# A change to a kernel

A Trainium2 kernel in raw Bass for eight cores. Each change is traced through the code before it is run; then its result is given, and at the end why.

## The inputs

From the reference program:

~~~python
D_MODEL = 1024
BATCH = 16
SEQ = 256
DEPTH = 2
DEC_BATCH = 4
DEC_SEQ = 1024
PAST_LEN = 512
GRID_W = 64
MIX_WIDTH = 1024
MLA_HEADS = 4
NOPE_DIM = 128
ROPE_DIM = 64
V_DIM = 128
QK_DIM = NOPE_DIM + ROPE_DIM
MLA_WIDTH = MLA_HEADS * V_DIM
Q_LORA = 384
KV_LORA = 256
POOL_GROUPS = 4
POOL_GROUP_DIM = 64
POOL_WIDTH = POOL_GROUPS * POOL_GROUP_DIM
POOL_WINDOWS = (2, 4, 8, 16)
CONV_WIDTH = 256
CONV_K = 3
IN_SPLITS = (Q_LORA, KV_LORA, ROPE_DIM, MLA_WIDTH, POOL_WIDTH, POOL_WIDTH,
             CONV_WIDTH, CONV_WIDTH, CONV_WIDTH, CONV_WIDTH)
IN_WIDTH = sum(IN_SPLITS)
ROPE_BASE = 10000.0
AXIS_DIM = ROPE_DIM // 2
Q_BLOCK = 128
ATTN_SCALE = QK_DIM ** -0.5
EPS = 1e-6
def setup_inputs(seed: int = 0) -> dict:
    key = jax.random.key(seed)
    ks = jax.random.split(key, 24)
    f32 = jnp.float32
    nrm = lambda k, s, sc: jax.random.normal(k, s, f32) * sc
    gain = lambda k, s: 1.0 + 0.1 * jax.random.normal(k, s, f32)
    return {
        "x_prompt": nrm(ks[0], (BATCH, SEQ, D_MODEL), 1.0),
        "x_sample": nrm(ks[1], (DEC_BATCH, DEC_SEQ, D_MODEL), 1.0),
        "cache_ckv": nrm(ks[2], (DEC_BATCH, DEPTH, PAST_LEN, KV_LORA), 1.0),
        "cache_krope": nrm(ks[3], (DEC_BATCH, DEPTH, PAST_LEN, ROPE_DIM), 1.0),
        "c": nrm(ks[4], (DEC_BATCH, D_MODEL), 1.0),
        "c_ctx": nrm(ks[5], (D_MODEL,), 1.0),
        "w_mod": nrm(ks[6], (DEPTH, D_MODEL, 3 * D_MODEL), 0.5 * D_MODEL ** -0.5),
        "b_mod": nrm(ks[7], (DEPTH, 3 * D_MODEL), 0.02),
        "g_norm": gain(ks[8], (DEPTH, D_MODEL)),
        "w_in": nrm(ks[9], (DEPTH, D_MODEL, IN_WIDTH), D_MODEL ** -0.5),
        "g_q": gain(ks[10], (DEPTH, Q_LORA)),
        "w_uq": nrm(ks[11], (DEPTH, Q_LORA, MLA_HEADS * QK_DIM), Q_LORA ** -0.5),
        "g_kv": gain(ks[12], (DEPTH, KV_LORA)),
        "w_ukv": nrm(ks[13], (DEPTH, KV_LORA, MLA_HEADS * (NOPE_DIM + V_DIM)), KV_LORA ** -0.5),
        "pool_w": nrm(ks[14], (DEPTH, POOL_GROUPS, POOL_GROUP_DIM, POOL_GROUP_DIM), POOL_GROUP_DIM ** -0.5),
        "pool_s": gain(ks[15], (DEPTH, POOL_WIDTH)),
        "conv_w": nrm(ks[16], (DEPTH, CONV_K, CONV_WIDTH), CONV_K ** -0.5),
        "w_out": nrm(ks[17], (DEPTH, MIX_WIDTH, D_MODEL), MIX_WIDTH ** -0.5),
        "g_final": gain(ks[18], (D_MODEL,)),
    }
~~~

## The kernel

This version passes the check below. Parts that the changes do not touch are left out, as marked.

~~~python
import contextlib
import numpy as np
import concourse.bass as bass
import concourse.mybir as mybir
from concourse.bass_utils import run_bass_kernel_spmd
F32 = mybir.dt.float32
BF = mybir.dt.bfloat16
AF = mybir.ActivationFunctionType
ALU = mybir.AluOpType
D = 1024
T = 1024
NKEY = 1536
# ... lines 13 to 29 left out
CONST_B = ("g_qT", "g_kvT", "pool_sT", "conv_wT", "g_finalT", "convfix")
RING_ORDER = {0: (1, 2, 0), 1: (0, 1, 2)}
GATE_ROW = {"gm": 0, "gp": 4, "gc": 6}
W_CONV, W_SQ, W_PX, W_CKV, W_KR, W_RS, W_ROPE, W_ALL = 0, 3088, 5648, 6672, 8720, 9744, 11792, 12816
# ... lines 34 to 46 left out
def stage_steps(l):
# ... lines 48 to 65 left out
        h, half = i // 4, i // 2 % 2
# ... lines 67 to 71 left out
    conv = []
    n = 0
    for li in (3, 4, 5):
        if l == 0:
            steps.append(("bias", (li,)))
        for kind, idx, _ in WIN_LOADS[li][2]:
            for half in range(2):
                if kind == "cc" and idx == 1 and half == 0:
                    steps += conv
                    conv = []
                steps.append(("win", kind, idx, half))
                if kind == "cb" and half == 1:
                    conv += [("conv", idx, k) for k in range(7)]
                for _ in range(1 + n % 2):
                    if prep:
                        steps.append(prep.pop(0))
                    if conv:
                        steps.append(conv.pop(0))
# ... lines 90 to 92 left out
    for kt in range(12):
        steps.append(("v", kt))
        if conv:
            steps.append(conv.pop(0))
        if late and kt > 0:
            steps.append(late.pop(0))
    steps += late + conv
    pieces = mod_pieces(l)
    out, n, due = [], 0, 0
    for s in steps:
        out.append(s)
        if s[0] in ("win", "px"):
            n += 1
            if n > 26:
                due += 4
            if due >= 8 and pieces:
                due -= 8
                out.append(("mod",) + pieces.pop(0))
    return out + [("mod",) + p for p in pieces]
def unit(u):
    return u // 16, u // 4 % 4, (u // 16) * 4 + u % 4
def pool_terms(j, g):
    terms = [(j, 128 * ((0 if j == 0 else 4 if j == 7 else 8 if j % 2 == 0 else 12) + g), 0, 128)]
    if j > 0:
        terms.append((j - 1, 2048 + 8 * ((8 if (j - 1) in (1, 3, 5) else 0) + g), 0, 8))
    if j < 7:
        terms.append((j + 1, 2048 + 8 * ((12 if j in (1, 3, 5) else 4) + g), 120, 8))
    return terms
class Marks:
    def __init__(self, known, sems):
        self.known, self.sems = known, sems
        self.made, self.count, self.passed = {}, {}, {}
    def sig(self, sem, *names, by=1):
        self.count[sem] = self.count.get(sem, 0) + by
        for n in names:
            self.made[n] = (sem, self.count[sem])
        return self.sems[sem] if self.known else self.sems["any"]
    def at(self, eng, *names):
        if not self.known:
            return [(self.sems["any"], 1)]
        best = {}
        for n in names:
            if n is not None:
                sem, v = self.known[n]
                best[sem] = max(best.get(sem, 0), v)
        out = []
        for sem, v in best.items():
            if self.passed.get((eng, sem), 0) < v:
                self.passed[(eng, sem)] = v
                out.append((self.sems[sem], v))
        return out
class Banks:
    def __init__(self):
        self.of, self.held, self.turn = {}, {}, 0
    def take(self, tile, n=8, bank=None):
        if bank is None:
            bank = self.turn % n
            self.turn += 1
        before = self.held.get(bank)
        self.held[bank] = tile
        self.of[tile] = bank
        return bank, (None if before is None else ("free", before))
def build_once(known, names):
    nc = bass.Bass("TRN2", target_bir_lowering=False)
    dr = {}
    def din(name, shape):
        dr[name] = nc.dram_tensor(name, list(shape), F32, kind="ExternalInput").ap()
    def dout(name, shape):
# ... lines 161 to 167 stand in the diff
    din("pool_sT", (128, DEPTH, 2)); din("conv_wT", (128, DEPTH, 2, 3)); din("w_out", (DEPTH, 2, 128, 4096))
    din("g_finalT", (128, 8))
    dout("yT", (D, T)); dout("ckvT_out", (DEPTH, 256, T)); dout("krT_out", (DEPTH, 64, T))
    with contextlib.ExitStack() as stack:
        def sb(name, shape, dt):
            return stack.enter_context(nc.sbuf_tensor(name, list(shape), dt))
        xT = sb("xT_s", (128, 8, T), F32)
        hT = sb("hT", (128, 8, T), BF)
        mixT = sb("mixT", (128, 8, T), BF)
        ring = [sb("ring%d" % i, (128, 4096), BF) for i in range(3)]
        work = sb("work", (128, W_ALL), F32)
        knT = [sb("knT%d" % i, (128, NKEY), BF) for i in range(4)]
        qnT = [sb("qnT%d" % i, (128, T), BF) for i in range(4)]
        qrT = [sb("qrT%d" % i, (128, T), BF) for i in range(4)]
        krall = sb("krall", (128, NKEY), BF)
        ckvall = sb("ckvall", (128, 2, NKEY), BF)
        poolA = sb("poolA_s", (128, 2176), BF)
        pwpad = [sb("pwpad%d" % i, (128, 4, 128), BF) for i in range(DEPTH)]
        cs = sb("cs_s", (128, T), F32)
        wq = sb("wq", (128, 3, 1024), BF)
# ... lines 188 to 194 stand in the diff
            ("cvec", (128, 8)), ("b_modT", (128, DEPTH, 24)), ("g_normT", (128, DEPTH, 8)),
            ("g_qT", (128, DEPTH, 3)), ("g_kvT", (128, DEPTH, 2)), ("pool_sT", (128, DEPTH, 2)),
            ("conv_wT", (128, DEPTH, 2, 3)), ("g_finalT", (128, 8)), ("convfix", (128, 1)))}
        small["cs"] = cs
        gqs = sb("gqs", (128, DEPTH, 3), F32)
        scb = sb("scb", (128, 8), BF)
        nwb = sb("nwb", (128, DEPTH, 2, 2), F32)
        b1 = sb("b1", (128, 8), F32)
        shiftb = sb("shiftb", (128, 8), BF)
        bias = sb("bias", (128, len(BIAS)), F32)
        modT = sb("modT", (128, DEPTH, 24), F32)
        gs = sb("gs", (128, DEPTH, 8), F32)
# ... lines 207 to 214 stand in the diff
        zT = work[:, W_CONV + 2048:W_CONV + 2048 + 1026]
        sqs = work[:, W_SQ:W_SQ + 2560].bitcast(BF).rearrange("p (a b) -> p a b", a=5)
        pxtok = work[:, W_PX:W_PX + 1024].bitcast(BF)
        ckvT = work[:, W_CKV:W_CKV + 2048].rearrange("p (a b) -> p a b", a=2)
        krT = work[0:64, W_KR:W_KR + 1024]
        pooledT = work[64:128, W_KR:W_KR + 1024].bitcast(BF).rearrange("p (a b) -> p a b", a=4)
        rs = [work[:, W_RS + i * 1024:W_RS + (i + 1) * 1024] for i in range(2)]
        ropeA, ropeB = work[0:64, W_ROPE:W_ROPE + 512], work[0:64, W_ROPE + 512:W_ROPE + 1024]
        ssb = [work[:, i * 1536:(i + 1) * 1536] for i in range(2)]
        prob = [work[:, W_SQ + i * 768:W_SQ + (i + 1) * 768].bitcast(BF) for i in range(4)]
        prob.append(hT[:, :, :].rearrange("p a b -> p (a b)")[:, 6144:7680])
        probT = [work[:, W_CKV + i * 1536:W_CKV + (i + 1) * 1536].bitcast(BF).rearrange("p (k q) -> p k q", k=12)
                 for i in range(3)]
        recT = [work[:, W_ROPE + i * 256:W_ROPE + (i + 1) * 256] for i in range(2)]
        gateR = [work[:, W_ROPE + 512 + i * 256:W_ROPE + 512 + (i + 1) * 256] for i in range(2)]
        sqx = [work[:, W_SQ:W_SQ + 2048].bitcast(BF).rearrange("p (a b) -> p a b", a=8), mixT[:, :, 0:512]]
        mscale = [work[:, o + i * 512:o + (i + 1) * 512].bitcast(BF) for o, n in ((W_CONV, 6), (W_PX, 2)) for i in range(n)]
        mshift = [t[:, 0:1024] for t in (*knT, *qnT)]
        pxb = qnT[3][:, :].bitcast(F32)
        mlate = [t[:, :] for t in mslot] + [work[:, i * 512:(i + 1) * 512].bitcast(BF) for i in range(5)]
        mramp = [[wq[:, i, 0:1024] for i in range(3)] +
                 [ring[win_slot(l, 5)][:, i * 1024:(i + 1) * 1024] for i in range(4)] for l in range(DEPTH)]
        xnb = [work[:, W_CKV + i * 512:W_CKV + (i + 1) * 512] for i in range(4)]
        psS = [stack.enter_context(nc.psum_tensor("psS%d" % i, [128, 1536], F32)) for i in range(2)]
        psO = [stack.enter_context(nc.psum_tensor("psO%d" % i, [128, 512], F32)) for i in range(2)]
        psG = [psS[i][:, c * 512:(c + 1) * 512] for i in range(2) for c in range(3)] + [psO[0][:, :], psO[1][:, :]]
        sems = {n: stack.enter_context(nc.semaphore("s_" + n)) for n in names}
        m = Marks(known, sems)
        sig, at = m.sig, m.at
        banks = Banks()
        def hsl(half):
            return slice(half * 512, (half + 1) * 512)
        block = stack.enter_context(nc.Block())
        @block.tensor
        def _(e):
            def stat(tile, aps, made, n=8):
                b, free = banks.take(tile, n)
                for s, v in at("pe", free, "ones"):
                    e.wait_ge(s, v)
                for i, ap in enumerate(aps):
                    for s, v in at("pe", made[i]):
                        e.wait_ge(s, v)
                    ins = e.matmul(psG[b], ones[:, :], ap, start=(i == 0), stop=(i == len(aps) - 1))
                ins.then_inc(sig("pe_stat", tile), 1)
            def xstat(n, half):
                stat(("st", n, half), [sqx[half][:, c, :] for c in range(8)], [("sq", n, c, half) for c in range(8)])
            def first_stats():
                tiles = [("st", 0, half) for half in range(2)]
                frees = [banks.take(tiles[half], bank=half) for half in range(2)]
                for s, v in at("pe", "ones"):
                    e.wait_ge(s, v)
                for c in range(8):
                    for half in range(2):
                        for s, v in at("pe", ("sq", 0, c, half)):
                            e.wait_ge(s, v)
                        ins = e.matmul(psG[half], ones[:, :], sqx[half][:, c, :], start=(c == 0), stop=(c == 7))
                        if c == 7:
                            ins.then_inc(sig("pe_stat", tiles[half]), 1)
            def first_scale(k):
                tile = ("scale", k)
# ... lines 275 to 293 left out
            def col_bias(loads):
# ... lines 295 to 299 left out
                for li in loads:
# ... lines 301 to 303 left out
                    for kind, idx, _ in WIN_LOADS[li][2]:
                        off = CHUNK[kind, idx][1]
                        for k in range(8):
                            if kind == "px":
                                ins = e.matmul(psG[b][:, 256:512], shiftb[:, k:k + 1].broadcast_to([128, 128]),
# ... lines 309 to 443 left out
                    for k in range(2):
                        for s, v in at("pe", ("wkv", l), ("ctxc", l) if kb == 0 else ("ckvall", l, k)):
                            e.wait_ge(s, v)
                        ins = e.matmul(psG[b], wkv[:, k, h * 128:(h + 1) * 128], ckvall[:, k, kb * 512:(kb + 1) * 512],
                                       start=(k == 0), stop=(k == 1))
                else:
                    _, h, half = tile
                    c0 = h * 128 if kind == "qn" else 512 + h * 128
                    for k in range(3):
                        for s, v in at("pe", ("wq", l), ("cqn", l, k)):
                            e.wait_ge(s, v)
                        ins = e.matmul(psG[b], wq[:, k, c0:c0 + 128], sqs[:, k, hsl(half)], start=(k == 0), stop=(k == 2))
                ins.then_inc(sig("pe_small", name), 1)
            def stage(l):
                for step in stage_steps(l):
                    if step[0] == "win":
                        if l > 0 and step[1] == "cq" and step[3] == 0:
                            if step[2] == 0:
                                win_together(l, 0)
                        elif l > 0 or step[1:] not in OPENING:
                            win(l, *step[1:])
                    elif step[0] == "px":
                        px(l, step[1])
                    elif step[0] == "xst":
                        xstat(l, step[1])
                    elif step[0] == "nq":
                        half = step[1]
                        stat(("nq", l, half), [sqs[:, i, hsl(half)] for i in range(3)],
                             [("cqsq", l, i, half) for i in range(3)])
                    elif step[0] == "nkv":
                        half = step[1]
                        stat(("nkv", l, half), [sqs[:, 3 + i, hsl(half)] for i in range(2)],
                             [("ckvsq", l, i, half) for i in range(2)])
                    elif step[0] == "mod":
                        mod_piece(step[1:])
                    elif step[0] == "shift":
                        first_shift(step[1])
                    elif step[0] == "bias":
                        col_bias(step[1])
                        if step[1] == (2,):
                            banks.turn = 2
                    elif step[0] in ("v", "pool", "pooly", "kn", "qn", "qr"):
                        small_tile(l, step)
            def scores(l, u):
                _, h, t = unit(u)
                for c in range(3):
                    b, free = banks.take(("S", l, u, c), bank=3 * (u % 2) + c)
                    for s, v in at("pe", free, ("kn out", l, h, c), ("qn out", l, h, t // 4)):
                        e.wait_ge(s, v)
                    e.matmul(psG[b], qnT[h][:, t * 128:(t + 1) * 128], knT[h][:, c * 512:(c + 1) * 512],
                             start=True, stop=False)
                    for s, v in at("pe", ("ctxk", l) if c == 0 else ("kr bf", l, c - 1), "poolconst",
                                   ("qr out", l, h, t // 4)):
                        e.wait_ge(s, v)
                    ins = e.matmul(psG[b], qrT[h][0:68, t * 128:(t + 1) * 128], krall[0:68, c * 512:(c + 1) * 512],
                                   start=False, stop=True)
                ins.then_inc(sig("pe_s", ("S", l, u)), 1)
            def spread(l, p):
                b, free = banks.take(("O", l, p), bank=6 + p % 2)
                for s, v in at("pe", free, ("rlo", l, p), "poolconst"):
# ... lines 504 to 512 stand in the diff
                for kt in range(12):
                    for s, v in at("pe", ("v out", l, kt), ("PT", l, 2 * p), ("PT", l, 2 * p + 1), ("recT", l, p)):
                        e.wait_ge(s, v)
                    ins = e.matmul(psG[6 + p % 2][:, 0:256], vtok[:, kt * 512 + h * 128:kt * 512 + (h + 1) * 128],
                                   probT[p % 3][:, kt, :], start=(kt == 0), stop=(kt == 11))
                ins.then_inc(sig("pe_o", ("Ofull", l, p)), 1)
            def wout(l, half, oc, n):
                ob, mm = oc // 4, oc % 4
                slot = ring[wout_slot(l, ob)]
                b, free = banks.take(("wo", l, oc, half), n)
                for s, v in at("pe", free, ("wout", l, ob)):
                    e.wait_ge(s, v)
                for k in range(8):
                    for s, v in at("pe", ("mix", l, k, half)):
                        e.wait_ge(s, v)
                    ins = e.matmul(psG[b], slot[:, k * 512 + mm * 128:k * 512 + (mm + 1) * 128], mixT[:, k, hsl(half)],
                                   start=(k == 0), stop=(k == 7))
                ins.then_inc(sig("pe_out", ("wo", l, oc, half)), 1)
            def last_wout(q, oc):
                ob, mm = oc // 4, oc % 4
                slot = ring[wout_slot(DEPTH - 1, ob)]
                b, free = banks.take(("wo", DEPTH - 1, oc, "q", q))
                for s, v in at("pe", free, ("wout", DEPTH - 1, ob)):
                    e.wait_ge(s, v)
                for k in range(8):
                    for s, v in at("pe", ("mix", DEPTH - 1, k, 1)):
                        e.wait_ge(s, v)
                    ins = e.matmul(psG[b][:, 0:256], slot[:, k * 512 + mm * 128:k * 512 + (mm + 1) * 128],
                                   mixT[:, k, q * 256:(q + 1) * 256], start=(k == 0), stop=(k == 7))
                ins.then_inc(sig("pe_out", ("wo", DEPTH - 1, oc, "q", q)), 1)
            def last_stat(q):
                if q == 0:
                    xstat(DEPTH, 0)
                    return
                b, free = banks.take(("st", DEPTH, "q", q))
                for s, v in at("pe", free):
                    e.wait_ge(s, v)
                for c in range(8):
                    for s, v in at("pe", ("sq", DEPTH, c, "q", q)):
                        e.wait_ge(s, v)
                    ins = e.matmul(psG[b][:, 0:256], ones[:, :], sqx[1][:, c, (q - 2) * 256:(q - 1) * 256],
                                   start=(c == 0), stop=(c == 7))
                ins.then_inc(sig("pe_stat", ("st", DEPTH, "q", q)), 1)
            def attention(l):
                for s in range(NU):
                    scores(l, s)
                    for i in {2: (0, 1), 3: (2, 3), 4: (4, 5), 5: (6,)}.get(s, ()):
                        ramp_piece(l, i)
                    if s >= 6 and s % 2 == 0:
                        values(l, (s - 6) // 2)
                    if s >= 5 and s % 2 == 1:
                        spread(l, (s - 5) // 2)
                wout(l, 0, 0, 6)
                values(l, 13)
                spread(l, 14)
                wout(l, 0, 1, 6)
                wout(l, 0, 2, 6)
                values(l, 14)
                spread(l, 15)
                wout(l, 0, 3, 6)
# ... lines 573 to 599 left out
        def _(e):
# ... lines 601 to 651 left out
            def stage(l):
                for step in stage_steps(l):
# ... lines 654 to 657 left out
                    elif step[0] == "win":
# ... lines 659 to 664 left out
                        elif kind in GATE_ROW:
# ... lines 666 to 668 left out
                            e.activation(out=mixT[:, row, hsl(half)], in_=psG[banks.of[tile]], func=AF.Silu,
                                         bias=shift).then_inc(sig("a_win", ("free", tile), ("gate", l, row, half)), 1)
                        elif kind == "cc":
                            for s, v in at("act", tile, ("cqn", l, 2), ("conv", l, 0) if idx else None,
# ... lines 673 to 701 left out
            def exps(l, u):
                for s, v in at("act", ("Sc", l, u), ("PT", l, u - 5) if u > 4 else ("win used", l, 5),
                               ("rec", l, (u - 4) // 2) if u > 3 else ("rec", l - 1, 15) if l else None,
# ... lines 705 to 708 left out
            def reciprocals(l, p):
                for s, v in at("act", ("R", l, p), ("gateR", l, p - 2) if p > 1 else ("qr out", l, 3, 1)):
                    e.wait_ge(s, v)
                e.activation(out=recT[p % 2], in_=psG[6 + p % 2][:, 256:512],
                             func=AF.Copy).then_inc(sig("a_r", ("recT", l, p)), 1)
# ... lines 714 to 762 left out
        def _(e):
# ... lines 764 to 817 left out
            def rope(tile, half, out, made, shift=None):
# ... lines 819 to 822 left out
                for out1, rows, name in ((ropeA, slice(0, 64), "a"), (ropeB, slice(64, 128), "b")):
                    free = [("free", tile)] if name == "b" else []
                    if shift is None:
                        e.tensor_tensor(out=out1, in0=ps[rows, :], in1=cs[rows, hsl(half)],
                                        op=ALU.mult).then_inc(sig("d_rope", made + (name,), *free), 1)
                    else:
                        e.scalar_tensor_tensor(out=out1, in0=ps[rows, :], scalar=shift[rows, :], in1=cs[rows, hsl(half)],
# ... lines 830 to 844 left out
            def win(l, kind, idx, half):
# ... lines 846 to 863 left out
                elif kind == "cb":
                    for s, v in at("dve", ("cqn", l, 2), ("conv", l, 0) if idx else None, None if l else ("bias", kind, idx)):
# ... lines 866 to 873 left out
                elif kind == "ch":
                    for s, v in at("dve", ("cc out", l, idx, half), ("edge", l), ("conv", l, 0) if idx else None,
# ... lines 876 to 910 left out
            def conv(l, i, k):
                cw = small["conv_wT"]
                done = ("conv", l, i)
# ... lines 914 to 934 left out
            def small_tile(l, tile):
# ... lines 936 to 941 left out
                if kind == "pooly":
                    _, half, c = tile
                    for s, v in at("dve", ("gate", l, 4 + c, half)):
# ... lines 945 to 965 left out
            def stage(l):
                for step in stage_steps(l):
# ... lines 968 to 984 left out
                    elif step[0] == "conv" and step[2] < 5:
                        conv(l, *step[1:])
# ... lines 987 to 996 left out
            def scores_out(l, u):
                for s, v in at("dve", ("S", l, u), ("exp", l, u - 2) if u > 1 else ("conv", l, 1),
                               ("conv", l, 0)):
# ... lines 1000 to 1003 left out
            def reciprocal(l, p):
                c = (2 * p) % 4
                for s, v in at("dve", ("exp", l, 2 * p + 1), ("rlo", l, p - 2) if p > 1 else ("rlo", l - 1, p + 14) if l else None):
                    e.wait_ge(s, v)
                e.reciprocal(out=rec[:, c:c + 2], in_=sums[:, c:c + 2]).then_inc(sig("d_rec", ("rec", l, p)), 1)
            def finish(l, p):
                half, h, t = unit(2 * p)
                cols = slice(t * 128, t * 128 + 256)
                made = [("mix", l, h, half)] if p % 2 else []
                for s, v in at("dve", ("Ofull", l, p), ("gateR", l, p)):
                    e.wait_ge(s, v)
                e.tensor_tensor(out=mixT[:, h, cols], in0=psG[6 + p % 2][:, 0:256], in1=gateR[p % 2],
# ... lines 1016 to 1024 left out
            def last_residual(q, oc):
                name = ("wo", DEPTH - 1, oc, "q", q)
                cols = slice(q * 256, (q + 1) * 256)
# ... lines 1028 to 1033 left out
            def final(c, q):
                cols = hsl(0) if q == 0 else slice(q * 256, (q + 1) * 256)
# ... lines 1036 to 1038 left out
                e.scalar_tensor_tensor(out=xT[:, c, cols], in0=xT[:, c, cols], scalar=small["g_finalT"][:, c:c + 1],
# ... lines 1040 to 1116 left out
            for l in range(DEPTH):
                for i in range(2):
                    for j, kk in enumerate((0, 2)):
                        e.tensor_scalar(out=nwb[:, l, i, j:j + 1], in0=small["conv_wT"][:, l, i, kk:kk + 1],
                                        scalar1=small["convfix"][:, 0:1], scalar2=-1.0, op0=ALU.mult,
# ... lines 1122 to 1126 left out
        def _(e):
# ... lines 1128 to 1136 left out
                    e.wait_ge(s, v)
                for i, (ll, j) in enumerate(ramp_pieces(l)):
                    e.dma_start(out=mramp[l][i], in_=dr["w_mod"][ll, j]).then_inc(
                        sig("mramp%d" % i, ("wmod", ll, j), by=16), 16)
            def late_pieces(a, b):
                for i in range(a, b):
                    for s, v in at("pool", ("mod",) + pieces[6 + i] if i < 3 else ("exp", 0, NU - 1)):
                        e.wait_ge(s, v)
                    e.dma_start(out=mlate[i], in_=dr["w_mod"][1, 8 + i]).then_inc(
                        sig("mlate%d" % i, ("wmod", 1, 8 + i), by=16), 16)
            def load_piece(i):
                if i >= len(pieces):
                    return
                l, j = pieces[i]
                for s, v in at("pool", ("mod",) + pieces[i - 3] if 2 < i < 9 else None, ("late",) if l > 0 and j > 15 else None):
                    e.wait_ge(s, v)
                e.dma_start(out=mslot[i % 3][:, :], in_=dr["w_mod"][l, j]).then_inc(
                    sig("mslot%d" % (i % 3), ("wmod", l, j), by=16), 16)
            def load_win(l, li, before):
                c0, w, _ = WIN_LOADS[li]
                slot = win_slot(l, li)
                for s, v in at("pool", before):
                    e.wait_ge(s, v)
                e.dma_start(out=ring[slot][:, 0:8 * w], in_=dr["w_in"][l][:, 8 * c0:8 * (c0 + w)]).then_inc(
                    sig("ring%d" % slot, ("win", l, li), by=16), 16)
            def load_wout(l, ob):
                slot = wout_slot(l, ob)
                for s, v in at("pool", ("win used", l, 3 + ob)):
                    e.wait_ge(s, v)
                e.dma_start(out=ring[slot][:, :], in_=dr["w_out"][l, ob]).then_inc(
                    sig("ring%d" % slot, ("wout", l, ob), by=16), 16)
            def load_kv(l):
                for s, v in at("pool", ("v", l - 1, 11) if l else None):
                    e.wait_ge(s, v)
                e.dma_start(out=wkv[:, :, :].rearrange("p k n -> p (k n)"), in_=dr["w_ukv"][l]).then_inc(
                    sig("wkv", ("wkv", l), by=16), 16)
                for k in range(2):
                    e.dma_start(out=ckvall[:, k, 0:512], in_=dr["ctx_ckvT"][l, k * 128:(k + 1) * 128, :]).then_inc(
                        sig("ctxc%d" % l, ("ctxc", l), by=16), 16)
            def load_q(l):
                for s, v in at("pool", ("ramp", l - 1) if l else None):
                    e.wait_ge(s, v)
                e.dma_start(out=wq[:, :, :].rearrange("p k n -> p (k n)"), in_=dr["w_uq"][l]).then_inc(
                    sig("wq", ("wq", l), by=16), 16)
            def load_kr(l):
                for s, v in at("pool", ("S", l - 1, NU - 1) if l else None):
                    e.wait_ge(s, v)
                e.dma_start(out=krall[0:64, 0:512], in_=dr["ctx_krT"][l, :, :]).then_inc(
                    sig("ctxk%d" % l, ("ctxk", l), by=16), 16)
            def load_pool():
                e.dma_start(out=poolA[:], in_=dr["poolA"][:]).then_inc(sig("poolA", "poolA", by=16), 16)
            def pool_consts():
                for h in range(4):
                    e.dma_start(out=qrT[h][64:68, :], in_=dr["maskq"][:, :]).then_inc(sig("constp", by=16), 16)
                e.dma_start(out=krall[64:68, :], in_=dr["maskk"][:, :]).then_inc(sig("constp", by=16), 16)
                e.dma_start(out=ident[:, :], in_=dr["ident"][:, :]).then_inc(sig("constp", by=16), 16)
                for s, v in at("pool", "zero pw"):
                    e.wait_ge(s, v)
                for l in range(DEPTH):
                    for g in range(4):
# ... lines 1197 to 1213 stand in the diff
                                op=ALU.mult).then_inc(sig("p_g", ("gateR", l, p)), 1)
            def conv_gates(l, i):
                for s, v in at("pool", ("conv", l, i, 4), ("cb out", l, i, 0), ("cb out", l, i, 1)):
                    e.wait_ge(s, v)
                e.tensor_tensor(out=acc, in0=acc, in1=cbT, op=ALU.mult).then_inc(sig("p_conv", ("conv", l, i, 5)), 1)
                for s, v in at("pool", ("conv", l, i, 5), ("gate", l, 6 + i, 0), ("gate", l, 6 + i, 1)):
                    e.wait_ge(s, v)
                e.tensor_tensor(out=mixT[:, 6 + i, :], in0=acc, in1=mixT[:, 6 + i, :], op=ALU.mult).then_inc(
                    sig("p_conv", ("conv", l, i), ("mix", l, 6 + i, 0), ("mix", l, 6 + i, 1)), 1)
            for s, v in at("pool", ("x", 4)):
                e.wait_ge(s, v)
            slot = ring[win_slot(0, 0)]
            e.dma_start(out=slot[:, 0:2048], in_=dr["w_in"][0][:, 0:2048]).then_inc(sig("win a", ("win a", 0, 0), by=16), 16)
            for k in range(2):
                first_scale(k)
            e.dma_start(out=slot[:, 2048:4096], in_=dr["w_in"][0][:, 2048:4096]).then_inc(
                sig("ring%d" % win_slot(0, 0), ("win", 0, 0), by=16), 16)
            for k in range(2, 8):
                first_scale(k)
            made = 0
            for l in range(DEPTH):
                if l == 0:
                    load_win(0, 1, None)
                    for k in range(8):
                        first_shift(k)
                    load_win(0, 2, None)
                    load_kv(0)
                    load_q(0)
                    made = 2
                else:
                    load_win(l, 1, ("wo", l - 1, 3, 1))
                    load_win(l, 2, ("wo", l - 1, 7, 1))
                    load_kv(l)
                    load_q(l)
                    load_piece(9)
                for step in stage_steps(l):
                    if step == ("win", "ckv", 0, 1):
                        load_win(l, 3, ("win used", l, 0))
                    elif step == ("win", "gm", 1, 1):
                        load_win(l, 4, ("win used", l, 1))
                        if l == 0:
                            load_pool()
                            for i in range(3):
                                load_piece(i)
                    elif step == ("px", 3):
                        load_win(l, 5, ("win used", l, 2))
                        if l == 0:
                            pool_consts()
                            load_kr(0)
                    elif step == ("v", 0):
                        load_ramp(l)
                        if l == 0:
                            late_pieces(0, 3)
                    elif step == ("win", "ch", 0, 1):
                        load_wout(l, 0)
                    elif step == ("win", "cc", 1, 1):
                        load_wout(l, 1)
                    elif step[0] == "mod" and l == 0:
                        made += 1
                        if made < 9:
                            load_piece(made)
                    elif step[0] == "conv" and step[2] == 4:
# ... lines 1276 to 1292 left out
        def _(e):
# ... lines 1294 to 1319 left out
            for q in (0, 2, 3):
                cols = hsl(0) if q == 0 else slice(q * 256, (q + 1) * 256)
# ... lines 1322 to 1334 left out
def _pool_blocks(seq_len):
    L = seq_len
    blocks = np.zeros((32, 128, 128), np.float32)
    for g, w in enumerate(POOL_WINDOWS):
        A = np.zeros((1024, 1024), np.float32)
# ... lines 1340 to 1345 left out
        blocks[g] = A[0:128, 0:128]
        blocks[4 + g] = A[896:1024, 896:1024]
        blocks[8 + g] = A[256:384, 256:384]
        blocks[12 + g] = A[128:256, 128:256]
        blocks[16 + g] = A[0:128, 128:256]
        blocks[20 + g] = A[128:256, 0:128]
        blocks[24 + g] = A[128:256, 256:384]
        blocks[28 + g] = A[256:384, 128:256]
    blocks = blocks.transpose(1, 0, 2)
    near = np.concatenate([blocks[:, i:i + 4, c:c + 8] for i, c in ((16, 0), (20, 120), (24, 0), (28, 120))], axis=1)
    return np.concatenate([blocks[:, 0:16].reshape(128, -1), near.reshape(128, -1)], axis=1)
def _rope_tables(L, identity):
    if identity:
        cos = np.ones((L, 32), np.float32)
        sin = np.zeros((L, 32), np.float32)
    else:
        rows = L // 64
        row = np.repeat(np.arange(rows), 64).astype(np.float64)
        col = np.tile(np.arange(64), rows).astype(np.float64)
        inv = 1.0 / (10000.0 ** (np.arange(0, 32, 2, dtype=np.float64) / 32.0))
        ang = np.concatenate([row[:, None] * inv, col[:, None] * inv], axis=-1)
        cos, sin = np.cos(ang).astype(np.float32), np.sin(ang).astype(np.float32)
    cs = np.zeros((128, L), np.float32)
    cs[0:32] = cos.T
    cs[32:64] = cos.T
    cs[64:96] = -sin.T
    cs[96:128] = sin.T
    return cs
def _win_columns():
    cut = lambda a, n: list(range(a, a + n))
    cols = cut(0, 640) + cut(704, 384) + cut(640, 64) + cut(672, 32) + cut(640, 32) + cut(1088, 384) + cut(2496, 256)
    cols += cut(1984, 128) + cut(2240, 128) + cut(1728, 128) + cut(1472, 256)
    return cols + cut(2112, 128) + cut(2368, 128) + cut(1856, 128)
def _uq_columns():
    cols = [h * 192 + i for h in range(4) for i in range(128)]
    for h in range(4):
        r = h * 192 + 128
        cols += list(range(r, r + 64)) + list(range(r + 32, r + 64)) + list(range(r, r + 32))
    return cols
def _by_partition(w):
    n, rows, c = w.shape
    return np.ascontiguousarray(w.reshape(n, rows // 128, 128, c).transpose(0, 2, 1, 3).reshape(n, 128, -1))
_NC_CACHE = {}
def make_in_maps(x_prompt, x_sample, cache_ckv, cache_krope, c, c_ctx, w_mod, b_mod, g_norm, w_in,
                 g_q, w_uq, g_kv, w_ukv, pool_w, pool_s, conv_w, w_out, g_final):
    f = lambda a: np.ascontiguousarray(np.asarray(a, dtype=np.float32))
    x_prompt, x_sample, cache_ckv, cache_krope, c, c_ctx = map(f, (x_prompt, x_sample, cache_ckv, cache_krope, c, c_ctx))
    w_mod, b_mod, g_norm, w_in, g_q, w_uq, g_kv, w_ukv = map(f, (w_mod, b_mod, g_norm, w_in, g_q, w_uq, g_kv, w_ukv))
    pool_w, pool_s, conv_w, w_out, g_final = map(f, (pool_w, pool_s, conv_w, w_out, g_final))
    def pvec(v):
        v = np.asarray(v)
        lead = v.shape[:-1]
        C = v.shape[-1] // 128
        return np.ascontiguousarray(np.moveaxis(v.reshape(lead + (C, 128)), -1, 0))
    shared = {
        "w_mod": np.ascontiguousarray(w_mod.reshape(DEPTH, 8, 128, 24, 128).transpose(0, 3, 2, 1, 4).reshape(DEPTH, 24, 128, 1024)),
        "b_modT": pvec(b_mod), "g_normT": pvec(g_norm), "g_qT": pvec(g_q),
        "w_in": np.concatenate([_by_partition(w_in[:, :, _win_columns()[c0:c0 + w]]) for c0, w, _ in WIN_LOADS], axis=2),
        "w_uq": _by_partition(w_uq[:, :, _uq_columns()]), "g_kvT": pvec(g_kv),
        "w_ukv": _by_partition(w_ukv.reshape(DEPTH, 256, 4, 2, 128).transpose(0, 1, 3, 2, 4).reshape(DEPTH, 256, 1024)),
# ... lines 1406 to 1412 stand in the diff
    cs_p = _rope_tables(1024, True)
    cs_s = _rope_tables(1024, False)
    in_maps = []
    for core in range(8):
        m = dict(shared)
        if core < 4:
            xs = x_prompt[core * 4:(core + 1) * 4].reshape(T, D)
            m["xT"] = np.ascontiguousarray(xs.T)
            m["cvec"] = pvec(c_ctx)
            m["ctx_ckvT"] = np.zeros((DEPTH, 256, 512), np.float32)
            m["ctx_krT"] = np.zeros((DEPTH, 64, 512), np.float32)
            seq = np.arange(T) // 256
            mq = np.zeros((4, T), np.float32)
            mq[seq, np.arange(T)] = 1.0
            mk = np.full((4, NKEY), BIG, np.float32)
            for j in range(4):
                mk[j, 512 + np.where(seq == j)[0]] = 0.0
            m["maskq"], m["maskk"] = mq, mk
            m["cs"] = cs_p
            m["poolA"] = blocks_p
            m["convfix"] = np.ones((128, 1), np.float32)
        else:
            b = core - 4
            m["xT"] = np.ascontiguousarray(x_sample[b].T)
            m["cvec"] = pvec(c[b])
            m["ctx_ckvT"] = np.ascontiguousarray(np.transpose(cache_ckv[b], (0, 2, 1)))
            m["ctx_krT"] = np.ascontiguousarray(np.transpose(cache_krope[b], (0, 2, 1)))
            mq = np.zeros((4, T), np.float32)
            mq[0] = 1.0
            m["maskq"], m["maskk"] = mq, np.zeros((4, NKEY), np.float32)
            m["cs"] = cs_s
            m["poolA"] = blocks_s
            m["convfix"] = np.zeros((128, 1), np.float32)
        in_maps.append(m)
    return in_maps
def kernel(**inputs):
    in_maps = make_in_maps(**inputs)
    if "nc" not in _NC_CACHE:
        _NC_CACHE["nc"] = build_program()
    nc = _NC_CACHE["nc"]
    res = run_bass_kernel_spmd(nc, in_maps, core_ids=list(range(8)))
    return assemble(res.results)
def assemble(R):
    y_prompt = np.zeros((16, 256, D), np.float32)
    y_sample = np.zeros((4, 1024, D), np.float32)
    state_ckv = np.zeros((16, DEPTH, 256, 256), np.float32)
    state_krope = np.zeros((16, DEPTH, 256, 64), np.float32)
    for core in range(8):
        yT = np.asarray(R[core]["yT"])
        if core < 4:
            y_prompt[core * 4:(core + 1) * 4] = yT.T.reshape(4, 256, D)
            ck = np.asarray(R[core]["ckvT_out"])
            kr = np.asarray(R[core]["krT_out"])
            state_ckv[core * 4:(core + 1) * 4] = np.transpose(ck.reshape(DEPTH, 256, 4, 256), (2, 0, 3, 1))
            state_krope[core * 4:(core + 1) * 4] = np.transpose(kr.reshape(DEPTH, 64, 4, 256), (2, 0, 3, 1))
        else:
            y_sample[core - 4] = yT.T
    return (y_prompt, y_sample, state_ckv, state_krope)
~~~

## The check

Each version is built for the chip and then run in the instruction-level simulator with its race detector on. The run must end, and the outputs must be finite and agree with the reference within bounds. A version can fail by a data race, a semaphore race, a deadlock, NaN or inf, wrong values, a read of memory that it has not written, or a refusal by the build. The simulator fills memory that was never written with NaN and refuses most reads of bytes that still belong to an earlier tile.

## Change 1, to the kernel above

~~~diff
--- before.py
+++ after.py
@@ -161,7 +161,7 @@
         dr[name] = nc.dram_tensor(name, list(shape), F32, kind="ExternalOutput").ap()
     din("xT", (D, T)); din("cvec", (128, 8)); din("ctx_ckvT", (DEPTH, 256, 512)); din("ctx_krT", (DEPTH, 64, 512))
     din("maskq", (4, T)); din("maskk", (4, NKEY)); din("cs", (128, T)); din("poolA", (128, 2176))
-    din("convfix", (128, 1)); din("ident", (128, 128))
+    din("convfix", (128, 1)); din("ident", (128, 64))
     din("w_mod", (DEPTH, 24, 128, 1024)); din("b_modT", (128, DEPTH, 24)); din("g_normT", (128, DEPTH, 8))
     din("w_in", (DEPTH, 128, 8 * IN_W)); din("g_qT", (128, DEPTH, 3)); din("w_uq", (DEPTH, 128, 3072))
     din("g_kvT", (128, DEPTH, 2)); din("w_ukv", (DEPTH, 128, 2048)); din("pool_w", (DEPTH, 4, 64, 64))
@@ -188,7 +188,7 @@
         wkv = sb("wkv", (128, 2, 1024), BF)
         mslot = [sb("mslot%d" % i, (128, 1024), BF) for i in range(3)]
         ones = sb("ones", (128, 128), BF)
-        ident = sb("ident_s", (128, 128), BF)
+        ident = sb("ident_s", (128, 64), BF)
         epsT = sb("epsT", (128, 1), F32)
         warm = sb("warm", (128, 1), F32)
         small = {n: sb(n + "_s", s, F32) for n, s in (
@@ -207,8 +207,7 @@
         lowest = sb("lowest", (128, 4), F32)
         sums = sb("sums", (128, 4), F32)
         rec = sb("rec", (128, 4), F32)
-        rhi = sb("rhi", (128, 4), BF)
-        rlo = sb("rlo", (128, 4), BF)
+        rsplit = sb("rsplit", (128, 2, 4), BF)
         vtok = hT[:, :, :].rearrange("p a b -> p (a b)")[:, 0:6144]
         cqT = [work[:, W_CONV + i * 1024:W_CONV + (i + 1) * 1024] for i in range(3)]
         acc, cbT = cqT[0], cqT[1]
@@ -504,9 +503,10 @@
                     e.wait_ge(s, v)
                 for t in range(2):
                     c = (2 * p + t) % 4
-                    out = psG[b][:, 256 + t * 128:256 + (t + 1) * 128]
-                    e.matmul(out, rhi[:, c:c + 1].broadcast_to([128, 128]), ident[:, :], start=True, stop=False)
-                    ins = e.matmul(out, rlo[:, c:c + 1].broadcast_to([128, 128]), ident[:, :], start=False, stop=True)
+                    for i in range(2):
+                        q0 = 256 + t * 128 + i * 64
+                        ins = e.matmul(psG[b][:, q0:q0 + 64], rsplit[:, i, c:c + 1].broadcast_to([128, 128]), ident[:, :],
+                                       start=True, stop=True)
                 ins.then_inc(sig("pe_r", ("R", l, p)), 1)
             def values(l, p):
                 _, h, _ = unit(2 * p)
@@ -1197,17 +1197,23 @@
                         e.dma_start(out=pwpad[l][64:128, g, (g % 2) * 64:(g % 2) * 64 + 64],
                                     in_=dr["pool_w"][l, g, :, :]).then_inc(sig("constp", "poolconst", by=16), 16)
             def split(l, p):
-                c = (2 * p) % 4
+                c = slice((2 * p) % 4, (2 * p) % 4 + 2)
+                rows = slice(0, 64), slice(64, 128)
                 for s, v in at("pool", ("rec", l, p), ("R", l, p - 2) if p > 1 else ("R", l - 1, p + 14) if l else None):
                     e.wait_ge(s, v)
-                e.tensor_copy(out=rhi[:, c:c + 2], in_=rec[:, c:c + 2]).then_inc(sig("p_r", ("rhi", l, p)), 1)
-                for s, v in at("pool", ("rhi", l, p)):
-                    e.wait_ge(s, v)
-                e.tensor_tensor(out=rlo[:, c:c + 2], in0=rec[:, c:c + 2], in1=rhi[:, c:c + 2],
-                                op=ALU.subtract).then_inc(sig("p_r", ("rlo", l, p)), 1)
+                for s, v in at("pool", ("rlo", l, 14) if p == 15 else ("gateR", l, p - 1) if p else ("conv", l, 1)):
+                    e.wait_ge(s, v)
+                for i in range(2):
+                    for s, v in at("pool", ("rlo", l, p, 0) if i else None):
+                        e.wait_ge(s, v)
+                    e.tensor_copy(out=rsplit[rows[i], i, c], in_=rec[rows[i], c]).then_inc(sig("p_r", ("rhi", l, p, i)), 1)
+                    for s, v in at("pool", ("rhi", l, p, i)):
+                        e.wait_ge(s, v)
+                    e.tensor_tensor(out=rsplit[rows[1 - i], i, c], in0=rec[rows[i], c], in1=rsplit[rows[i], i, c],
+                                    op=ALU.subtract).then_inc(sig("p_r", ("rlo", l, p), ("rlo", l, p, i)), 1)
             def gates(l, p):
                 half, h, t = unit(2 * p)
-                for s, v in at("pool", ("recT", l, p), ("gate", l, h, half),
+                for s, v in at("pool", ("recT", l, p), ("gate", l, h, half), ("rlo", l, p if p < 14 else 15),
                                ("free", ("O", l, p - 2)) if p > 1 else ("qr out", l, 3, 1)):
                     e.wait_ge(s, v)
                 e.tensor_tensor(out=gateR[p % 2], in0=recT[p % 2], in1=mixT[:, h, t * 128:t * 128 + 256],
@@ -1406,7 +1412,7 @@
         "pool_w": pool_w, "pool_sT": pvec(pool_s),
         "conv_wT": np.ascontiguousarray(np.transpose(conv_w.reshape(DEPTH, 3, 2, 128), (3, 0, 2, 1))),
         "w_out": np.stack([_by_partition(w_out[:, :, i * 512:(i + 1) * 512]) for i in range(2)], axis=1),
-        "g_finalT": pvec(g_final), "ident": np.eye(128, dtype=np.float32),
+        "g_finalT": pvec(g_final), "ident": np.tile(np.eye(64, dtype=np.float32), (2, 1)),
     }
     blocks_p = _pool_blocks(256)
     blocks_s = _pool_blocks(1024)
~~~

### Trace

1. The diff, hunk by hunk.
   - `din("ident", (128, 64))`: the DRAM input narrows.
   - `ident_s` becomes 128x64 bf16.
   - `rhi` and `rlo` (128x4 bf16 each) become `rsplit` (128, 2, 4) bf16.
   - `spread`: PSUM bank 6 + p%2, columns 256..511. Four matmuls of N=64, each with start and stop set, replace four of N=128 in accumulating pairs.
   - `split`, on Pool: two half-partition rounds of copy and subtract, semaphore `p_r`, with new waits on `gateR`, `conv` and `rlo`.
   - `gates`, on Pool: an extra wait on `("rlo", l, p if p < 14 else 15)`.
   - Host: `ident` is two 64x64 identities stacked.

2. Does the algebra give the same result? For i=0 the copy writes `rsplit[0:64, 0, c]` = hi(rec[0:64]). The subtract writes `rsplit[rows[1 - i], i, c]`, that is rows 64..127 of plane 0, with rec[0:64] - hi. The matmul computes out[m, q] = sum over k of rsplit[k, 0, c] * ident[k, q]. Since ident[k, q] is 1 at k=q and k=q+64, this is hi[q] + lo[q] for queries 0..63. For i=1, rows 64..127 hold the hi part of rec[64:128] and rows 0..63 its lo part, so queries 64..127 result. With t=1, i=1, q0 = 256+128+64 = 448 and the write ends at 512, the end of the bank. The value is hi + lo, summed in fp32 as before.

3. Is any byte of `rsplit` read unwritten? For p=0, c is 0..2; for p=1, 2..4; for p=15, (30)%4=2, so 2..4. The two rounds write both 64-row halves of both planes for those two columns. `spread` reads columns c = (2p+t)%4, exactly these, after `("rlo", l, p)`. Every plane and row read has a writer.

4. Which count does `("rlo", l, p)` name, since it is signalled twice? `sig` sets `self.made[n]` on each call, so the later call (i=1) wins. The `p_r` increments for layer 0, p=0 run rhi0=1, rlo0=2, rhi1=3, rlo1=4; p=1 gives 5..8; p=15 gives 61..64; layer 1 starts at 65. PE therefore waits for 4 at p=0. The second round waits on `("rlo", l, p, 0)` = 2 before it starts, and each subtract waits on its own rhi. All four are finished at value 4.

5. Can a later increment overtake an earlier one on `p_r`? The half-partition operations use different Pool cores, and the Trainium skill's GPSIMD engine page says consecutive Pool instructions are no barrier between cores. Inside one split the chain 1, 2, 3, 4 is fully waited. From p to p+1, with p below 14, `gates(l, p)` waits rlo p, and `split(l, p+1)` waits `("gateR", l, p)`. For p=14 to 15, split 15 waits `("rlo", l, 14)`. Into layer 1, `gates(0, 14)` waits rlo 15. So every next group of increments is held until the previous group is complete, and the cross-core reads of rsplit are fenced too.

6. Is a buffer overwritten too early? `split(p)` reuses its columns after `("R", l, p - 2)`, signalled on the last of the four PE matmuls, which complete in order. Layer 1 uses `("R", l-1, p+14)`. `rec` is rewritten by `reciprocal` after `("rlo", l, p - 2)`, which is the last read of rec. Both hazards close on those waits.

7. Do the four start flags in one bank damage anything? By the skill's PSUM page, `first_mm` clears written-bits over the whole bank but not data. Each new matmul is a complete group, so nothing accumulates onto a cleared bit. `values` then starts its own group in columns 0..255 after `("recT", l, p)`, so R has already been read. No open group exists in that bank when `spread` runs.

8. Can the added waits form a cycle? Pool now needs gateR(p-1) before split(p), and gateR(p-1) needs recT(p-1). On PE, spread(p) sits at s = 2p+5; values(p-1), which already waits `("recT", l, p-1)`, sits at s = 2p+4. For p=5 that is s=15 and s=14. So recT(p-1) never depends on spread(p). gateR(p-1) also needs `free` of O(p-3), which spread(p-1) has itself waited for. At p=0, `("conv", l, 1)` is made by Pool's `conv_gates`, whose conv steps all end inside `stage_steps`, before attention.

9. The tail: `gates(l, 14)` waits rlo 15, so split 15 must come before gates 14 in Pool's stream, and split(p+1) must come after gates(p) below that. The Pool attention loop is left out. The conditions (`p == 15`, `p < 14`) fit a stream of gates 13, split 14, split 15, gates 14, gates 15. rlo 15 needs rec 15, hence exp 31, and R 13. On PE, scores 31 and spread 13 precede the tail, so neither needs gateR 14. DVE's `finish(14)` must stand after `reciprocal(15)`; that order is also left out, but PE reaches values 14 only after scores 31 and spread 14. No printed line makes a cycle.

10. Are the new operands legal? The subtract reads both inputs at the same start partition, 0 or 64, and writes 64 or 0. `rope` writes 0:64 from rows 64:128 on DVE, so a moved output start is in use there. For Pool, the Trainium skill says that each core works on its native 16 partitions for `tensor_tensor`; it does not state a refusal of a different output start. This is the least supported access. All operands are in SBUF, 64 partitions, and the bf16 offsets are even bytes.

11. Remaining consumers: the `ident` DMA copies `[:, :]` to `[:, :]`, 128x64 on both sides, under `constp`, and `spread` waits "poolconst". `("rhi", l, p)` without i has no printed waiter. SBUF does not grow: rsplit takes 16 bytes for 8 + 8, and ident shrinks.

12. Weighing: the arithmetic, coverage, counts and reuse waits all close. The riskiest access is the partition-crossing write `out=rsplit[rows[1 - i], i, c]` on Pool, which PE reads only after its wait on `("rlo", l, p)`. The residual risks are a refusal of that shift and a different hidden Pool order, which would deadlock. The forecast is that the version passes.

Verdict before the run: it passes the check (chance of passing: 83 in 100).

### Result

The version passed the check. It also gave the right result on a Trainium2 chip.

## Why change 1 passed

A near version failed with a data race:

~~~text
RaceCondition: Serialization hazard (Pool instruction with Q7 core 4 reading SBUF partitions 64-79 then Pool instruction with Q7 core 0 reading SBUF partitions 64-79): the earlier instruction is Pool instruction #77 and engine Pool is only synchronized with Pool instructions through #76 when the current instruction issues; two Q7 cores both reading, or both writing, the same 16 SBUF partitions at the same time can corrupt data and hang the Pool engine (seen on trn2 hardware). Make the Pool engine wait for the earlier instruction's completion before it issues the current one.
Earlier instruction:
[cut]
~~~

From that version to this one:

~~~diff
--- before.py
+++ after.py
@@ -1202,14 +1202,17 @@
                 for s, v in at("pool", ("rec", l, p), ("R", l, p - 2) if p > 1 else ("R", l - 1, p + 14) if l else None):
                     e.wait_ge(s, v)
+                for s, v in at("pool", ("rlo", l, 14) if p == 15 else ("gateR", l, p - 1) if p else ("conv", l, 1)):
+                    e.wait_ge(s, v)
                 for i in range(2):
+                    for s, v in at("pool", ("rlo", l, p, 0) if i else None):
+                        e.wait_ge(s, v)
                     e.tensor_copy(out=rsplit[rows[i], i, c], in_=rec[rows[i], c]).then_inc(sig("p_r", ("rhi", l, p, i)), 1)
-                for i in range(2):
                     for s, v in at("pool", ("rhi", l, p, i)):
                         e.wait_ge(s, v)
                     e.tensor_tensor(out=rsplit[rows[1 - i], i, c], in0=rec[rows[i], c], in1=rsplit[rows[i], i, c],
-                                    op=ALU.subtract).then_inc(sig("p_r", ("rlo", l, p)), 1)
+                                    op=ALU.subtract).then_inc(sig("p_r", ("rlo", l, p), ("rlo", l, p, i)), 1)
             def gates(l, p):
                 half, h, t = unit(2 * p)
-                for s, v in at("pool", ("recT", l, p), ("gate", l, h, half),
+                for s, v in at("pool", ("recT", l, p), ("gate", l, h, half), ("rlo", l, p if p < 14 else 15),
                                ("free", ("O", l, p - 2)) if p > 1 else ("qr out", l, 3, 1)):
                     e.wait_ge(s, v)
~~~

The risk lies in which Q7 cores touch which partitions. In a Pool compute instruction the Q7 cores are counted from the start partition of the operand, so core 0 takes the operand's first 16 partitions. `conv_gates` and `gates` read operands starting at partition 0 across 128 rows, so core 4 reads 64-79. The round i=1 of `split` starts at 64, so its core 0 reads 64-79.

That is the pair of kinds in the near version's message: core 4, then core 0, on 64-79. Its text states that overlapping reads by two cores must be separated by a wait for completion. The message does not print the instructions: #77 is likely a full-height multiply of `conv_gates` or `gates`, and the later one likely the `tensor_copy` from `rec[rows[1], c]`.

The near version lacks `("rlo", l, 14) if p == 15 else ("gateR", l, p - 1) if p else ("conv", l, 1)`. Here `split(0)` waits for the last conv multiply, and later splits for the previous gate multiply. `split(15)` follows `split(14)`, whose operations have the same half-height shape.

The reverse order, core 0 and then core 4, is closed by `("rlo", l, p if p < 14 else 15)` in `gates`. The near version also lacks that; a version without only this wait was not run. The arithmetic holds because hi and lo meet through the two stacked identities.

The trace in hindsight. The forecast was right, but for an incomplete cause. Step 5 found the deciding waits, yet used them for increment order and data reads, not for two cores reading the same partitions.

Step 5 is false in "The half-partition operations use different Pool cores": counted from starts 0 and 64, both halves run on cores 0 to 3. The "cross-core reads of rsplit" it fences are therefore same-core within a split; the real crossing is with the 128-row multiplies. Step 8 weighed `("conv", l, 1)` only for deadlock.

The counts 4, 61..64 and 2p+5 against 2p+4 recount correctly. Step 9 rested on the left-out Pool and DVE order; the run settles that no deadlock arises. Step 10's doubt about the shifted Pool output is settled by the simulator and the chip run.

To carry over. When a Pool operation is split into half-partition pieces, count the Q7 cores from each operand's start partition, and check for a completion wait between it and full-height Pool neighbours, before and after, even when both only read.
